# A change to a kernel

A Trainium2 kernel in raw Bass. Each change is traced through the code before it is run; then its result is given, and at the end why.

## The inputs

From the reference program:

~~~python
D_MODEL = 1024
BATCH = 1
SEQ = 256
DEPTH = 1
PLE_DIM = 256
NORM_EPS = 1e-6
NEG_INF = -1e30
N_BRANCH = 4
BRANCH_WIDTH = D_MODEL // 2
ATTN_BLOCK = 128
SWA_HEADS = 8
SWA_KV_HEADS = 2
SWA_HEAD_DIM = 64
SWA_WINDOW = 128
HGRN_HEADS = 4
HGRN_KEY_DIM = 128
HGRN_VAL_DIM = 128
HGRN_CHUNK = 32
HGRN_MIN_F = 1e-6
NSA_HEADS = 8
NSA_KV_HEADS = 2
NSA_HEAD_DIM = 64
NSA_CMP_LEN = 32
NSA_CMP_STRIDE = 16
NSA_CMP_HIDDEN = 256
NSA_SEL_LEN = 64
NSA_TOP_N = 16
NSA_WINDOW = 512
NSA_FORCE_SCORE = 1e6
SSM_HEADS = 8
SSM_HEAD_DIM = 64
SSM_GROUPS = 2
SSM_STATE = 64
SSM_CONV = 4
SSM_CHUNK = 64
SSM_INNER = SSM_HEADS * SSM_HEAD_DIM
SSM_CONV_DIM = SSM_INNER + 2 * SSM_GROUPS * SSM_STATE
MOE_GROUPS = 4
MOE_EXPERTS_PER_GROUP = 8
MOE_EXPERTS = MOE_GROUPS * MOE_EXPERTS_PER_GROUP
MOE_TOP_K = 2
MOE_FF = D_MODEL // 4
IN_WIDTH = sum(w for _, w in IN_SPLITS)
kernel_name = 'hybrid_parallel_swa_hgrn2_nsa_ssd_hmoe'
~~~

The reference program's inputs, by name, type and shape:

~~~text
x: float32 [1, 256, 1024]
p: float32 [1, 1, 256, 256]
w_in: float32 [1, 1024, 9504]
g_mix: float32 [1, 1024]
attn_sinks: float32 [1, 8]
hgrn_lower_bounds: float32 [1, 512]
hgrn_norm_g: float32 [1, 512]
nsa_pos_k: float32 [1, 32, 64]
nsa_pos_v: float32 [1, 32, 64]
nsa_cmp_w1_k: float32 [1, 2048, 256]
nsa_cmp_w2_k: float32 [1, 256, 64]
nsa_cmp_w1_v: float32 [1, 2048, 256]
nsa_cmp_w2_v: float32 [1, 256, 64]
ssm_conv_w: float32 [1, 4, 768]
ssm_conv_b: float32 [1, 768]
ssm_dt_bias: float32 [1, 8]
ssm_A_log: float32 [1, 8]
ssm_D: float32 [1, 8]
ssm_norm_g: float32 [1, 512]
w_branch: float32 [1, 4, 512, 1024]
w_out: float32 [1, 1024, 1024]
g_ffn: float32 [1, 1024]
w_router_grp: float32 [1, 1024, 4]
w_router_exp: float32 [1, 1024, 32]
w_exp_gate: float32 [1, 32, 1024, 256]
w_exp_up: float32 [1, 32, 1024, 256]
w_exp_down: float32 [1, 32, 256, 1024]
g_ple: float32 [1, 1024]
w_ple_gate: float32 [1, 1024, 1024]
w_ple_proj: float32 [1, 256, 1024]
g_final: float32 [1024]
~~~

## The kernel

This version passes the check below. Parts that the changes do not touch are left out, as marked.

~~~python
from contextlib import ExitStack
import concourse.bass as bass
import numpy as np
from concourse import mybir
F32 = mybir.dt.float32
ALU = mybir.AluOpType
ACT = mybir.ActivationFunctionType
X = mybir.AxisListType.X
P = 128
T = 256
QT = T // P
D = 1024
KD = D // P
HEADS, HD = 8, 64
CMP_LEN, CMP_STRIDE = 32, 16
N_CMP = (T - CMP_LEN) // CMP_STRIDE + 1
CMP_PAIRS = CMP_LEN // 2
# ... lines 18 to 23 stand in the diff
NEG = -1e30
GELU_A, GELU_B = 0.7978845608028654, 0.044715
# ... lines 26 to 38 stand in the diff
    i, j = np.arange(P)[:, None], np.arange(P)[None, :]
    c[:, C_ID:C_ID + P] = i == j
# ... lines 41 to 53 left out
    c[:, C_IOTA:C_BIAS] = np.arange(EXPERTS)[None, :]
    for h in range(HEADS):
        at = C_BIAS + h * 3 * P
# ... lines 57 to 62 stand in the diff
        self.sem, self.n = sem, 0
    def on(self, ins):
        ins.then_inc(self.sem, 1)
        self.n += 1
        return self.n
def hybrid_layer(nc, a):
    ctx = ExitStack()
    with ctx:
        def sb(name, n):
            return ctx.enter_context(nc.sbuf_tensor("s_" + name, [P, n], F32))
        def sem(name):
            return ctx.enter_context(nc.semaphore(name))
# ... lines 75 to 79 left out
        p_dram = a["p"][0, 0].rearrange("(q p) d -> p q d", p=P)
        ring = [sb(f"wslot{i}", SLOT) for i in range(SLOTS)]
# ... lines 82 to 88 stand in the diff
        q_swa, q_nsa = sb("q_swa", 1024), sb("q_nsa", 1024)
        kc_raw, vc_raw = sb("kc_raw", 512), sb("vc_raw", 512)
        gate_raw, dt_raw = sb("gate_raw", QT * 24), sb("dt_raw", QT * 8)
        z_seg = sb("z_seg", 1024)
        hq, hf, hi, hg = sb("hq", 1024), sb("hf", 1024), sb("hi", 1024), sb("hg", 1024)
# ... lines 94 to 99 stand in the diff
            v = small[:, so[0]:so[0] + n]
            so[0] += n
# ... lines 102 to 104 left out
        def wk(n, at=None):
# ... lines 106 to 111 left out
        ident = cst[:, C_ID:C_ID + P]
        tri64, blk64 = cst[:, C_TRI64:C_TRI64 + P], cst[:, C_BLK64:C_BLK64 + P]
        tri32 = cst[:, C_TRI32:C_TRI32 + P]
        cm32, cm64 = cst[:, C_CM32:C_CM32 + 4], cst[:, C_CM64:C_CM64 + 2]
        scan_keep = cst[:, C_SCAN:C_SCAN + T]
# ... lines 117 to 129 stand in the diff
        vcP = wk(480).rearrange("p (g l c) -> p g l c", g=2, l=CMP_PAIRS)
        hid = wk(256).rearrange("p (v h g c) -> p v h g c", v=2, h=2, g=2)
# ... lines 132 to 167 left out
        ps = ctx.enter_context(nc.psum_tensor("ps", [P, 8, 512], F32))
        ssq, ms, rms, rstd = sm(2), sm(2), sm(2), sm(2)
# ... lines 170 to 181 left out
        cdec = sm(16)
        sssq, sms, srms, srstd = sm(2), sm(2), sm(2), sm(2)
# ... lines 184 to 194 stand in the diff
        ld_x = [sem("ld_x0"), sem("ld_x1")]
        ld_moe, ld_p = sem("ld_moe"), sem("ld_p")
        ld_w = [sem(f"ld_w{i}") for i in range(SLOTS)]
        dve_step, act_step, pool_step = sem("dve_step"), sem("act_step"), sem("pool_step")
        ssq_done, ms_done, sqrt_done = sem("ssq_done"), sem("ms_done"), sem("sqrt_done")
        xn_done, xT_done, hT_done = sem("xn_done"), sem("xT_done"), sem("hT_done")
        vec_t, vec_ready, zeroed = sem("vec_t"), sem("vec_ready"), sem("zeroed")
        proj_done, seg_ready = sem("proj_done"), sem("seg_ready")
        scores_done, max_done, sink_ready = sem("scores_done"), sem("max_done"), sem("sink_ready")
        exp_done, prob_done = sem("exp_done"), sem("prob_done")
        pT_done, pT_copied, pv_done, y_copied = sem("pT_done"), sem("pT_copied"), sem("pv_done"), sem("y_copied")
        gate_tanh = sem("gate_tanh")
        cmp_in, cmp_hid, cmp_gel, cmp_tanh, cmp_hready = (
            sem("cmp_in"), sem("cmp_hid"), sem("cmp_gel"), sem("cmp_tanh"), sem("cmp_hready"))
        cmp_kv, cmp_kvc, cmp_sc, cmp_sub, cmp_exp, cmp_p, cmp_pT, cmp_pTc = (
            sem("cmp_kv"), sem("cmp_kvc"), sem("cmp_sc"), sem("cmp_sub"), sem("cmp_exp"), sem("cmp_p"),
            sem("cmp_pT"), sem("cmp_pTc"))
        h_arg, h_exp, h_f, h_log, hg_tanh = sem("h_arg"), sem("h_exp"), sem("h_f"), sem("h_log"), sem("hg_tanh")
        h_diff, h_e, h_ops = sem("h_diff"), sem("h_e"), sem("h_ops")
        h_A, h_Am, h_U, h_S, h_O, h_osb, h_iB, h_sq = (
            sem("h_A"), sem("h_Am"), sem("h_U"), sem("h_S"), sem("h_O"), sem("h_osb"), sem("h_iB"), sem("h_sq"))
        h_ms, h_rms, h_y, h_yT, h_yTc = sem("h_ms"), sem("h_rms"), sem("h_y"), sem("h_yT"), sem("h_yTc")
        dt_arg, dt_log, s_conv, s_tanh, s_silu = sem("dt_arg"), sem("dt_log"), sem("s_conv"), sem("s_tanh"), sem("s_silu")
        s_X, s_Xcopy, s_acs, s_dec, s_B, s_Larg, s_Lexp, s_L = (
            sem("s_X"), sem("s_Xcopy"), sem("s_acs"), sem("s_dec"), sem("s_B"), sem("s_Larg"), sem("s_Lexp"), sem("s_L"))
        s_Y, s_state, s_off, s_y, s_sq, s_ms, s_rms, s_n, s_yT, s_yTc = (
            sem("s_Y"), sem("s_state"), sem("s_off"), sem("s_y"), sem("s_sq"), sem("s_ms"), sem("s_rms"), sem("s_n"),
            sem("s_yT"), sem("s_yTc"))
# ... lines 223 to 230 stand in the diff
        def cols(c0, n):
            return [(0, KD * n, w_in[:, :, c0:c0 + n])]
        def pair_cols(c0):
            return [(g * HD, w_in[:, :, c0 + g * 256:c0 + (g + 1) * 256]) for g in range(2)]
        items = []
# ... lines 236 to 261 left out
        count = [0] * SLOTS
# ... lines 263 to 267 left out
        def arrived(eng, name):
            eng.wait_ge(ld_w[slot_of[name]], landed[name])
        GRP = []
        for half in range(2):
# ... lines 272 to 280 left out
        for half in range(2):
# ... lines 282 to 285 left out
        for nm in ("hi", "hg"):
            for q in range(2):
                GRP.append((nm, nm, 512, [("tokq", 0, 512, q)]))
        for k in range(3):
            GRP.append(("xbc", "xd", 776, [("feat", (2 * k + i) * P, P) for i in range(2)]))
# ... lines 291 to 303 stand in the diff
        gpen = rt[:, 104:112].rearrange("p (q n) -> p q n", q=2)
        iom = rt[:, 128:160]
        cand = rt[:, 160:224].rearrange("p (q n) -> p q n", q=2)
        vmask = rt[:, 224:288].rearrange("p (q n) -> p q n", q=2)
        oh1 = rt[:, 288:352].rearrange("p (q n) -> p q n", q=2)
        oh2 = rt[:, 352:416].rearrange("p (q n) -> p q n", q=2)
# ... lines 310 to 320 left out
        def _(sp):
            def load(i):
                name, parts, _, _ = items[i]
                if i >= SLOTS:
                    sp.wait_ge(items[i - SLOTS][2], items[i - SLOTS][3])
                for part in parts:
                    if part[0] in ("pairs", "plain"):
                        kind, width, (at, src) = part
                        wide = ring[i % SLOTS][:, 0:KD * width].rearrange("p (c n) -> p c n", c=KD)
                        if kind == "pairs":
                            for c in range(KD):
                                dst = wide[:, c, 0:512].rearrange("p (j h d) -> p j h d", j=4, h=2)[:, :, at // HD, :]
                                sp.dma_start(dst, src[:, c, :].rearrange("p (j d) -> p j d", j=4)).then_inc(ld_w[i % SLOTS], 16)
                        else:
                            sp.dma_start(wide[:, :, at:at + src.shape[2]], src).then_inc(ld_w[i % SLOTS], 16)
                        continue
                    at, n, src = part[:3]
                    p0 = part[3] if len(part) > 3 else 0
                    np_, c, w = src.shape
                    dst = ring[i % SLOTS][p0:p0 + np_, at:at + n].rearrange("p (c n) -> p c n", c=c)
                    sp.dma_start(dst, src).then_inc(ld_w[i % SLOTS], 16)
            def rows(at, src, n):
                sp.dma_start(vrows[at:at + n, :], src).then_inc(ld_vec, 16)
            for q in range(QT):
                sp.dma_start(xv[:, q, :], x_dram[:, q, :]).then_inc(ld_x[q], 16)
            sp.dma_start(cst[:, 0:C_BIAS], a["cst"][:, 0:C_BIAS]).then_inc(ld_cst, 16)
# ... lines 347 to 354 left out
            rows(V_PV, a["nsa_pos_v"][0].rearrange("(l m) d -> l (m d)", m=2), 16)
            load(0)
# ... lines 357 to 363 stand in the diff
                load(i)
            sp.wait_ge(s_yTc, 2)
# ... lines 366 to 400 stand in the diff
            sp.wait_ge(o_dma, 32)
        @block.tensor
        def _(pe):
            def mm(out, lhsT, rhs, start, stop):
                return pe.matmul(out, lhsT, rhs, start=start, stop=stop, skip_group_check=True)
            def norm_T(m):
                for k in range(4):
                    for i in range(2):
                        c = 2 * k + i
                        for q in range(QT):
                            pe.wait_ge(xn_done, 2 * m + q + 1)
                            src = xnv[:, q, c:D:KD] if m == 1 else xnv[:, q, c * P:(c + 1) * P]
# ... lines 413 to 416 left out
            pe.transpose(ps[:, 6, 0:V_ALL], vrows[0:V_ALL, :], ident[0:V_ALL, 0:V_ALL]).then_inc(vec_t, 1)
            norm_T(0)
            def project(g):
                name, it, width, parts = GRP[g]
                bank = g % 2
                arrived(pe, it)
                if g == 0:
                    pe.wait_ge(hT_done, 4)
# ... lines 425 to 427 left out
                at = 0
# ... lines 429 to 486 left out
            def compress_hidden():
                pe.wait_ge(cmp_in, 2)
                pe.wait_ge(y_copied, 2)
                for v, (it, src) in enumerate((("w1k", kcP), ("w1v", vcP))):
                    arrived(pe, it)
                    w = weights(it, CMP_PAIRS, 256)
                    for hc in range(2):
                        at = 256 + (v * 2 + hc) * 2 * N_CMP
# ... lines 495 to 638 left out
            def merge_gate(i):
                n, k = ORDER[i // 4], i % 4
                it = f"g{n}{k // 2}"
# ... lines 642 to 697 left out
            for q in range(QT):
                for dh in range(2):
                    arrived(pe, f"wo{dh}")
                    if q == 0 and dh == 0:
                        pe.wait_ge(u_done, 16)
                    w = weights(f"wo{dh}", KD, 512)
                    for c in range(KD):
                        last = mm(ps[:, 4 + 2 * q + dh, :], uT[:, c * T + q * P:c * T + (q + 1) * P], w[:, c, :],
# ... lines 706 to 712 stand in the diff
                for c in range(KD):
                    last = mm(ps[:, 4, 64 * q:64 * q + 36], hTv[:, c, q * P:(q + 1) * P], wrv[:, c, :], c == 0, c == KD - 1)
            last.then_inc(rt_done, 1)
            pe.wait_ge(ld_p, 16)
            for k in range(2):
                for q in range(QT):
# ... lines 719 to 770 stand in the diff
                    for c in range(2):
                        last = mm(ps[:, 4 + 2 * q + dh, :], pv_[:, c, q * P:(q + 1) * P], w[:, c, dh * 512:(dh + 1) * 512],
                                  c == 0, c == 1)
            last.then_inc(ple_p, 1)
            norm_T(2)
# ... lines 776 to 782 stand in the diff
                    last.then_inc(ple_g, 1)
        @block.scalar
        def _(act):
            cp, A = act.copy, act.activation
            def square_root(m):
                for q in range(QT):
                    if m == 0:
                        act.wait_ge(ld_x[q], 16)
# ... lines 791 to 797 stand in the diff
                for q in range(QT):
                    act.wait_ge(ms_done, 2 * m + q + 1)
                    act.sqrt(rms[:, q:q + 1], ms[:, q:q + 1]).then_inc(sqrt_done, 1)
            square_root(0)
            def evac(g):
# ... lines 803 to 805 left out
                if name in ("kv_swa", "kv_slc", "kv_win"):
# ... lines 807 to 810 left out
                    cp(t[:, 512:768], b[:, 256:512]).then_inc(seg_ready, 1)
# ... lines 812 to 819 left out
                dst = {0: q_swa[:, 0:512], 1: q_swa[:, 512:1024], 3: gate_raw[:, :], 4: z_seg[:, 0:512],
# ... lines 821 to 836 left out
            def y_tile(s):
                tile, _, closes = tile_of(s)
                if closes:
                    act.wait_ge(pv_done, s + 1)
                    dst = (yT_a if tile < 4 else yT_c)[:, (tile % 4) * T:(tile % 4 + 1) * T]
# ... lines 842 to 900 left out
            def ssd_exp(q):
                act.wait_ge(s_Larg, q + 1)
                for g in range(2):
                    for c in range(2):
                        t = S_CHUNK * (c + 1) - 1
                        src = ps[HD * g:HD * (g + 1), 4 + g, t:512:P]
# ... lines 907 to 909 left out
            for i in range(16):
# ... lines 911 to 927 left out
                if i == 7:
# ... lines 929 to 938 left out
                    A(sdec, sdec, ACT.Exp).then_inc(s_dec, 1)
# ... lines 940 to 957 left out
            A(gexp, gexp, ACT.Exp).then_inc(rt_exp, 1)
            act.wait_ge(rt_d, 1)
# ... lines 960 to 977 stand in the diff
                    act.wait_ge(ple_g, 2 * dh + q + 1)
                    A(gth[q][:, :], ps[:, 2 * q + dh, :], ACT.Tanh, scale=0.5).then_inc(ple_tanh, 1)
                if dh == 0:
# ... lines 981 to 983 left out
        def _(dve):
            step = Count(dve_step)
            def dep(ins):
                step.on(ins)
                dve.wait_ge(dve_step, step.n)
            tt, ts, stt, cp = dve.tensor_tensor, dve.tensor_scalar, dve.scalar_tensor_tensor, dve.tensor_copy
            def norm(m):
                for q in range(QT):
                    dve.wait_ge(ssq_done, 2 * m + q + 1)
                    ts(ms[:, q:q + 1], ssq[:, q:q + 1], 1.0 / D, EPS, ALU.mult, ALU.add).then_inc(ms_done, 1)
# ... lines 994 to 1006 stand in the diff
            dve.wait_ge(vec_t, 1)
            dep(cp(vec[:, :], ps[:, 6, 0:V_ALL]))
            to_hT(0, vec[:, V_GMIX:V_GMIX + 8])
            dve.wait_ge(ld_small, 16 * 4)
            dep(ts(nsinks, sinks, -1.0, None, ALU.mult))
            ts(vgh, vec[:, V_GH:V_GH + 4], 0.5, None, ALU.mult)
            def slot_max(s):
                _, _, _, j, br = SLOT_LIST[s]
                dve.wait_ge(scores_done, s + 1)
                if s == 0:
                    dve.wait_ge(ld_bias, 16)
# ... lines 1018 to 1069 left out
            def compress_max():
                dve.wait_ge(cmp_sc, 1)
                dep(tt(cs, ps[:, 7, 256:496].rearrange("p (h q c) -> p h q c", h=8, q=2), cbias, ALU.add))
                cv = cs.rearrange("p h q c -> p (h q) c")
                dep(dve.tensor_reduce(cmx, cv, X, ALU.max, negate=True))
                tt(cv, cv, cmx[:, :, None].to_broadcast([P, 16, N_CMP]), ALU.add).then_inc(cmp_sub, 1)
            def compress_norm():
                dve.wait_ge(cmp_exp, 1)
                dve.wait_ge(zeroed, 1)
                cv = cs.rearrange("p h q c -> p (h q) c")
# ... lines 1080 to 1136 left out
            def hgrn_ops(h):
# ... lines 1138 to 1146 left out
                half = lambda v: v.rearrange("p (c a) -> p c a", c=H_NC)[:, :, 0:H_CHUNK // 2]
# ... lines 1148 to 1283 left out
            for i in range(16):
# ... lines 1285 to 1296 left out
                if i == 5:
# ... lines 1298 to 1302 left out
                    ts(dtm, dtr, 0.0, None, ALU.max).then_inc(dt_arg, 1)
# ... lines 1304 to 1314 left out
                if i == 10:
                    ssd_y(1)
                    dve.wait_ge(s_sq, 2)
                    ts(sms, sssq, 1.0 / 512, EPS, ALU.mult, ALU.add).then_inc(s_ms, 1)
# ... lines 1319 to 1327 left out
            for n in range(4):
                dve.wait_ge(wo_done, n + 1)
# ... lines 1330 to 1338 stand in the diff
            L4, L32 = lv[:, :, 0:4], lv[:, :, 4:36]
            def b3(v, n):
                return v[:, :, None].to_broadcast([P, 2, n])
            def first_max(out, vals, top, n):
                dep(tt(cand[:, :, 0:n], vals, b3(top, n), ALU.is_equal))
# ... lines 1344 to 1352 left out
            dep(tt(v4, L32.rearrange("p q (g e) -> p q g e", g=GROUPS), goh[:, :, :, None].to_broadcast([P, 2, GROUPS, EPG]), ALU.mult))
            dep(tt(v4, v4, gpen[:, :, :, None].to_broadcast([P, 2, GROUPS, EPG]), ALU.add))
            dep(dve.tensor_reduce(m1, vmask, X, ALU.max))
            first_max(oh1, vmask, m1, EXPERTS)
            dep(stt(vmask, oh1, -3e30, vmask, ALU.mult, ALU.add))
# ... lines 1358 to 1363 stand in the diff
            dve.wait_ge(rt_e, 1)
            dep(ts(w1, e21, 1.0, None, ALU.add))
            dep(dve.reciprocal(w1, w1))
            dep(tt(w1, w1, gw, ALU.mult))
            dep(tt(w2, w1, e21, ALU.mult))
# ... lines 1369 to 1401 stand in the diff
            for dh in range(2):
                for q in range(QT):
                    dve.wait_ge(ple_tanh, 2 * dh + q + 1)
# ... lines 1405 to 1407 left out
                    stt(c, b, 0.5, c, ALU.mult, ALU.add).then_inc(x4_done, 1)
# ... lines 1409 to 1453 left out
~~~

## The check

Each version is built for the chip and then run in the instruction-level simulator with its race detector on. The run must end, and the outputs must be finite and agree with the reference within bounds. A version can fail by a data race, a semaphore race, a deadlock, NaN or inf, wrong values, a read of memory that it has not written, or a refusal by the build. The simulator fills memory that was never written with NaN and refuses most reads of bytes that still belong to an earlier tile.

## Change 1, to the kernel above

~~~diff
--- before.py
+++ after.py
@@ -18,6 +18,9 @@
 H_HEADS, H_CHUNK, H_NC = 4, 32, T // 32
 S_CHUNK = 64
 GROUPS, EXPERTS, FF = 4, 32, 256
+CAP = 32
+QUADS = EXPERTS // 4
+MAX_OVER = 2 * T // (CAP + 1)
 EPG = EXPERTS // GROUPS
 PLE = 256
 EPS = 1e-6
@@ -26,13 +29,15 @@
 SWA_Q, SWA_KV, H_Q, H_F, H_I, H_G, NSA_Q = 0, 512, 768, 1280, 1792, 2304, 2816
 NSA_KV, NSA_GATE, SSM_Z, SSM_X, SSM_DT, MERGE = 3328, 4096, 4120, 4632, 5400, 5408
 SLOTS = 3
+SLOT_E = 3 * KD * FF
 SLOT = KD * 776
 C_ID, C_TRI64, C_BLK64, C_TRI32 = 0, 128, 256, 384
 C_CM32, C_CM64, C_SCAN, C_CBIAS = 512, 516, 518, 774
 C_CVALID = C_CBIAS + HEADS * QT * N_CMP
 C_IOTA = C_CVALID + QT * N_CMP
 C_BIAS = C_IOTA + EXPERTS
-C_ALL = C_BIAS + HEADS * 3 * P
+C_MOE = C_BIAS + HEADS * 3 * P
+C_ALL = C_MOE + 2 * P
 V_GMIX, V_GPLE, V_GH, V_GS, V_CB, V_CW, V_LB, V_PK, V_PV, V_ALL = 0, 8, 16, 20, 24, 30, 54, 58, 74, 90
 def shape_constants():
     c = np.zeros((P, C_ALL), np.float32)
@@ -57,6 +62,8 @@
         c[:, at:at + P] = np.where(j <= i, -slopes[h] * (i - j), NEG)
         c[:, at + P:at + 2 * P] = np.where(j > i, -slopes[h] * (i - j + P), NEG)
         c[:, at + 2 * P:at + 3 * P] = -slopes[h] * (i - j + P)
+    c[:, C_MOE:C_MOE + P] = i < j
+    c[:, C_MOE + P:C_ALL] = 1.0
     return c
 class Count:
     def __init__(self, sem):
@@ -82,7 +89,7 @@
         x = sb("x", QT * D)
         xn = sb("xn", QT * D)
         hT = sb("hT", KD * T)
-        cst = sb("cst", C_ALL)
+        cst = sb("cst", C_MOE)
         vrows = sb("vrows", P)
         vec = sb("vec", V_ALL)
         kv_swa, kv_slc, kv_win = sb("kv_swa", 768), sb("kv_slc", 768), sb("kv_win", 768)
@@ -94,6 +101,7 @@
         xbc = sb("xbc", 1536)
         yT_a, yT_c = sb("yT_a", 1024), sb("yT_c", 1024)
         small = sb("small", 512)
+        over = ctx.enter_context(nc.sbuf_tensor("s_over", [P, 16], mybir.dt.int32))
         work = sb("work", 8064)
         so = [0]
         def sm(n):
@@ -117,13 +125,13 @@
         cbias = cst[:, C_CBIAS:C_CVALID].rearrange("p (h q c) -> p h q c", h=HEADS, q=QT)
         cvalid = cst[:, C_CVALID:C_IOTA].rearrange("p (q c) -> p q c", q=QT)
         iota = cst[:, C_IOTA:C_BIAS]
-        bias = cst[:, C_BIAS:C_ALL].rearrange("p (g j b k) -> p g j b k", g=2, j=4, b=3)
+        bias = cst[:, C_BIAS:C_MOE].rearrange("p (g j b k) -> p g j b k", g=2, j=4, b=3)
         xv = x[:, :].rearrange("p (q d) -> p q d", q=QT)
         xnv = xn[:, :].rearrange("p (q d) -> p q d", q=QT)
         hTv = hT[:, :].rearrange("p (c t) -> p c t", c=KD)
         yT_b, yT_d = q_swa, q_nsa
         uT = cst[:, C_BIAS:C_BIAS + KD * T]
-        spare = cst[:, C_BIAS + KD * T:C_ALL]
+        spare = cst[:, C_BIAS + KD * T:C_MOE]
         sc = wk(768, 0).rearrange("p (u k) -> p u k", u=2)
         pT = wk(768).rearrange("p (u k) -> p u k", u=2)
         kcP = wk(480).rearrange("p (g l c) -> p g l c", g=2, l=CMP_PAIRS)
@@ -184,11 +192,18 @@
         assert so[0] <= 512, so[0]
         comb = z_seg[:, 0:QT * EXPERTS]
         wr = hq[:, 0:KD * 36]
-        actT = [hf[:, 0:512], hf[:, 512:1024]]
-        sil = [hi[:, 0:512], hi[:, 512:1024]]
+        gffn = hi[:, :]
+        ys = hi[:, :]
+        sil = [hf[:, 0:64], hf[:, 64:128]]
+        actT = [hf[:, 128:192], hf[:, 192:256]]
+        strict, ones = kv_slc[:, 0:P], kv_slc[:, P:2 * P]
+        gath = work[:, SLOT_E:SLOT_E + 1024].rearrange("p (c s) -> p c s", c=KD)
+        onehot = work[:, SLOT_E + 1024:SLOT_E + 1280]
+        onehot_w = work[:, SLOT_E + 1280:SLOT_E + 1536]
+        scat = work[:, SLOT_E + 1536:SLOT_E + 1792].rearrange("p (q t) -> p q t", q=QT)
+        f_sil, f_act = q_swa[:, 512:1024], q_nsa[:, 512:1024]
         rt = hg[:, :]
         gf = xbc[:, 0:1024]
-        gffn = z_seg[:, 64:72]
         pT_ple = q_nsa[:, 0:512]
         p_tok = q_swa[:, 0:512]
         ld_cmp, ld_vec, ld_cst, ld_bias, ld_small = sem("ld_cmp"), sem("ld_vec"), sem("ld_cst"), sem("ld_bias"), sem("ld_small")
@@ -223,8 +238,15 @@
         g_done, g_tanh, yp_done, u_done = sem("g_done"), sem("g_tanh"), sem("yp_done"), sem("u_done")
         wo_done, x2_done = sem("wo_done"), sem("x2_done")
         rt_done, rt_sub, rt_exp, rt_d, rt_e = sem("rt_done"), sem("rt_sub"), sem("rt_exp"), sem("rt_d"), sem("rt_e")
-        gu_done, silu_done, act_done, down_done, acc_free = (
-            sem("gu_done"), sem("silu_done"), sem("act_done"), sem("down_done"), sem("acc_free"))
+        gu_done, silu_done, act_done, down_done, sc_done, acc_done = (
+            sem("gu_done"), sem("silu_done"), sem("act_done"), sem("down_done"), sem("sc_done"), sem("acc_done"))
+        m_mask, m_pos, m_S, m_Sw, m_G, m_Gc, m_ST, m_STc, m_y = (
+            sem("m_mask"), sem("m_pos"), sem("m_S"), sem("m_Sw"), sem("m_G"), sem("m_Gc"), sem("m_ST"), sem("m_STc"),
+            sem("m_y"))
+        ld_e = [sem(f"ld_e{i}") for i in range(4)]
+        over_ready, ld_f, f_gu, f_silu, f_act_done, f_down, f_acc = (
+            sem("over_ready"), sem("ld_f"), sem("f_gu"), sem("f_silu"), sem("f_act"), sem("f_down"), sem("f_acc"))
+        x3_done = sem("x3_done")
         ple_T, ple_Tc, ple_p, ple_g, ple_tanh, x4_done = (
             sem("ple_T"), sem("ple_Tc"), sem("ple_p"), sem("ple_g"), sem("ple_tanh"), sem("x4_done"))
         out_done, o_dma = sem("out_done"), sem("o_dma")
@@ -291,13 +313,14 @@
         GRP.append(("dt", "xd", 776, [("tok", 768, 8)]))
         NG = len(GRP)
         assert NG == 24
-        def e_slot(e):
-            return (len(items) + e) % SLOTS
-        def e_landed(e):
-            return count[e_slot(e)] + 48 * (e // SLOTS + 1)
-        ple_slot = [e_slot(EXPERTS + k) for k in range(3)]
-        ple_landed = [e_landed(EXPERTS + k) - 32 for k in range(3)]
+        e_slot = [ring[(len(items) + k) % SLOTS] for k in range(SLOTS)] + [work]
         lg = rt[:, 0:72]
+        mask = rt[:, 416:480].rearrange("p (q n) -> p q n", q=2)
+        nmask = rt[:, 480:544].rearrange("p (q n) -> p q n", q=2)
+        posm = rt[:, 544:616].rearrange("p (q n) -> p q n", q=2)
+        comb_over = rt[:, 616:680].rearrange("p (q n) -> p q n", q=2)
+        cnt, isover, rank, over_f = rt[:, 680:712], rt[:, 712:744], rt[:, 744:776], rt[:, 776:792]
+        pick = q_swa[:, 512:512 + MAX_OVER * EXPERTS].rearrange("p (k e) -> p k e", k=MAX_OVER)
         gexp, gm, m1, m2, mn = rt[:, 72:80], rt[:, 80:82], rt[:, 82:84], rt[:, 84:86], rt[:, 86:88]
         gw, e21, w1, w2 = rt[:, 88:90], rt[:, 90:92], rt[:, 92:94], rt[:, 94:96]
         goh = rt[:, 96:104].rearrange("p (q n) -> p q n", q=2)
@@ -357,7 +380,7 @@
             for dst, src in ((sinks, "attn_sinks"), (alog, "ssm_A_log"), (dtb, "ssm_dt_bias"), (dskip, "ssm_D")):
                 sp.dma_start(dst, a[src][0].partition_broadcast(P)).then_inc(ld_small, 16)
             load(1)
-            sp.dma_start(cst[:, C_BIAS:C_ALL], a["cst"][:, C_BIAS:C_ALL]).then_inc(ld_bias, 16)
+            sp.dma_start(cst[:, C_BIAS:C_MOE], a["cst"][:, C_BIAS:C_MOE]).then_inc(ld_bias, 16)
             sp.dma_start(w2k, a["nsa_cmp_w2_k"][0].rearrange("(c p) d -> p c d", p=P)).then_inc(ld_cmp, 16)
             sp.dma_start(w2v, a["nsa_cmp_w2_v"][0].rearrange("(c p) d -> p c d", p=P)).then_inc(ld_cmp, 16)
             for i in range(2, len(items)):
@@ -366,35 +389,41 @@
             wrv = wr.rearrange("p (c n) -> p c n", c=KD)
             sp.dma_start(wrv[:, :, 0:GROUPS], a["w_router_grp"][0].rearrange("(p c) n -> p c n", c=KD)).then_inc(ld_moe, 16)
             sp.dma_start(wrv[:, :, GROUPS:36], a["w_router_exp"][0].rearrange("(p c) n -> p c n", c=KD)).then_inc(ld_moe, 16)
-            sp.dma_start(gffn, a["g_ffn"][0].rearrange("(p c) -> p c", c=KD)).then_inc(ld_moe, 16)
+            sp.dma_start(gffn, a["g_ffn"][0].partition_broadcast(P)).then_inc(ld_moe, 16)
+            sp.dma_start(kv_slc[:, 0:2 * P], a["cst"][:, C_MOE:C_ALL]).then_inc(ld_moe, 16)
             sp.dma_start(gf, a["g_final"].partition_broadcast(P)).then_inc(ld_moe, 16)
             sp.wait_ge(yp_done, 16)
             sp.dma_start(p_tok.rearrange("p (q n) -> p q n", q=2), p_dram).then_inc(ld_p, 16)
-            def load_expert(e, slot):
-                dst = ring[slot]
-                for at, src in ((0, w_gate), (2048, w_up), (4096, w_down)):
-                    sp.dma_start(dst[:, at:at + 2048], src[e]).then_inc(ld_w[slot], 16)
             w_gate = a["w_exp_gate"][0].rearrange("e (p c) n -> e p (c n)", c=KD)
             w_up = a["w_exp_up"][0].rearrange("e (p c) n -> e p (c n)", c=KD)
             w_down = a["w_exp_down"][0].rearrange("e (p c) n -> e p (c n)", c=2)
-            for e in range(SLOTS):
-                before = items[len(items) - SLOTS + e]
+            def load_expert(e, slot, arrived):
+                for at, src in ((0, w_gate), (2048, w_up), (4096, w_down)):
+                    sp.dma_start(slot[:, at:at + 2048], src[e]).then_inc(arrived, 16)
+            load_expert(3, e_slot[3], ld_e[3])
+            for k in range(SLOTS):
+                before = items[len(items) - SLOTS + k]
                 sp.wait_ge(before[2], before[3])
-                load_expert(e, e_slot(e))
-            with sp.Fori(0, 9) as it:
-                for k in range(SLOTS):
-                    sp.wait_ge(down_done, it * SLOTS + (k + 1))
-                    load_expert(bass.ds(it * SLOTS + (k + SLOTS), 1), e_slot(k))
-            for e in (30, 31):
-                sp.wait_ge(down_done, e - 2)
-                load_expert(e, e_slot(e))
+                load_expert(k, e_slot[k], ld_e[k])
+            with sp.Fori(1, QUADS) as it:
+                for k in range(4):
+                    sp.wait_ge(down_done, it * 4 + (k - 3))
+                    load_expert(bass.ds(it * 4 + k, 1), e_slot[k], ld_e[k])
             wp = a["w_ple_proj"][0].rearrange("(c p) n -> p c n", p=P)
             wg = a["w_ple_gate"][0].rearrange("(c p) n -> p c n", p=P)
             for k, src in enumerate((wp, wg[:, :, 0:512], wg[:, :, 512:1024])):
-                sp.wait_ge(down_done, 30 + k)
+                sp.wait_ge(down_done, EXPERTS - 3 + k)
                 n = src.shape[1] * src.shape[2]
-                sp.dma_start(ring[ple_slot[k]][:, 0:n].rearrange("p (c n) -> p c n", c=src.shape[1]), src)\
-                  .then_inc(ld_w[ple_slot[k]], 16)
+                sp.dma_start(e_slot[k][:, 0:n].rearrange("p (c n) -> p c n", c=src.shape[1]), src).then_inc(ld_e[k], 16)
+            sp.wait_ge(down_done, EXPERTS)
+            sp.wait_ge(over_ready, 1)
+            n_over = sp.value_load(over[0:1, 15:16], min_val=0, max_val=MAX_OVER)
+            with sp.If(n_over > 0):
+                with sp.Fori(0, MAX_OVER) as it:
+                    with sp.If(n_over > it):
+                        sp.wait_ge(f_acc, it + 1)
+                        e = sp.value_load(over[0:1, bass.ds(it, 1)], min_val=0, max_val=EXPERTS - 1)
+                        load_expert(bass.ds(e, 1), e_slot[3], ld_f)
             for q in range(QT):
                 sp.wait_ge(out_done, q + 1)
                 sp.dma_start(out_dram[:, q, :], xnv[:, q, :]).then_inc(o_dma, 16)
@@ -706,7 +735,7 @@
                                   c == 0, c == KD - 1)
                     last.then_inc(wo_done, 1)
             norm_T(1)
-            pe.wait_ge(ld_moe, 16 * 4)
+            pe.wait_ge(ld_moe, 16 * 5)
             pe.wait_ge(hT_done, 8)
             wrv = wr.rearrange("p (c n) -> p c n", c=KD)
             for q in range(QT):
@@ -719,52 +748,119 @@
                     last = pe.transpose(ps[:, 5, (2 * k + q) * P:(2 * k + q + 1) * P],
                                         p_tok[:, q * PLE + k * P:q * PLE + (k + 1) * P], ident)
             last.then_inc(ple_T, 1)
-            def gate_up(e, slot, sets, ready):
-                ready(e)
-                w = ring[slot]
+            pe.wait_ge(m_mask, 1)
+            mm(ps[:, 4, 0:32], strict, mask[:, 0, :], True, True)
+            mm(ps[:, 4, 32:64], strict, mask[:, 1, :], True, False)
+            mm(ps[:, 4, 32:64], ones, mask[:, 0, :], False, True)
+            mm(ps[:, 4, 64:96], ones, mask[:, 0, :], True, False)
+            mm(ps[:, 4, 64:96], ones, mask[:, 1, :], False, True).then_inc(m_pos, 1)
+            def gather(k, first=False):
+                pe.wait_ge(m_S, k + 1)
+                if not first:
+                    pe.wait_ge(m_Gc, k)
+                for c in range(KD):
+                    for q in range(QT):
+                        last = mm(ps[:, 4 + c // 4, (c % 4) * P:(c % 4 + 1) * P], xnv[:, q, c:D:KD],
+                                  onehot[:, q * P:(q + 1) * P], q == 0, q == 1)
+                last.then_inc(m_G, 1)
+            def scatter_matrix(k, first=False):
+                pe.wait_ge(m_Sw, k + 1)
+                if not first:
+                    pe.wait_ge(acc_done, k * 2)
+                for q in range(QT):
+                    last = pe.transpose(ps[:, 6, q * P:(q + 1) * P], onehot_w[:, q * P:(q + 1) * P], ident)
+                last.then_inc(m_ST, 1)
+            def gate_up(it, i, first=False):
+                pe.wait_ge(ld_e[i], it * 48 + 48)
+                if i == 0:
+                    pe.wait_ge(m_Gc, it + 1)
+                if not (first and i < 2):
+                    pe.wait_ge(act_done, it * 4 + (i - 1))
+                w = e_slot[i]
                 for b in range(2):
                     wv = w[:, b * 2048:(b + 1) * 2048].rearrange("p (c n) -> p c n", c=KD)
                     for j in range(2):
+                        at = b * 64 + j * 32
                         for c in range(KD):
-                            last = mm(ps[:, 2 * sets + b, j * T:(j + 1) * T], wv[:, c, j:FF:2], hTv[:, c, :],
+                            last = mm(ps[:, i % 2, at:at + CAP], wv[:, c, j:FF:2], gath[:, c, CAP * i:CAP * (i + 1)],
                                       c == 0, c == KD - 1)
                 last.then_inc(gu_done, 1)
-            def down(e, slot, sets):
-                pe.wait_ge(act_done, e + 1)
-                pe.wait_ge(acc_free, e + 1)
-                wv = ring[slot][:, 4096:6144].rearrange("p (j n) -> p j n", j=2)
-                av = actT[sets].rearrange("p (j t) -> p j t", j=2)
-                for q in range(QT):
-                    for dh in range(2):
-                        for j in range(2):
-                            last = mm(ps[:, 4 + 2 * q + dh, :], av[:, j, q * P:(q + 1) * P],
-                                      wv[:, j, dh * 512:(dh + 1) * 512], j == 0, j == 1)
+            def down(it, i):
+                pe.wait_ge(act_done, it * 4 + (i + 1))
+                wv = e_slot[i][:, 4096:6144].rearrange("p (j n) -> p j n", j=2)
+                for dh in range(2):
+                    for j in range(2):
+                        last = mm(ps[CAP * i:CAP * (i + 1), 2 + dh, :], actT[i % 2][:, j * CAP:(j + 1) * CAP],
+                                  wv[:, j, dh * 512:(dh + 1) * 512], j == 0, j == 1)
                 last.then_inc(down_done, 1)
-            def first(e):
-                pe.wait_ge(ld_w[e_slot(e)], e_landed(e))
-            gate_up(0, e_slot(0), 0, first)
-            with pe.Fori(0, 5) as it:
-                for k in range(6):
-                    def ready(e, k=k):
-                        n = k + 1
-                        pe.wait_ge(ld_w[e_slot(n)], it * 96 + e_landed(n))
-                        if n >= 2:
-                            pe.wait_ge(act_done, it * 6 + (n - 1))
-                        else:
-                            pe.wait_ge(acc_free, it * 6 + 1)
-                    gate_up(None, e_slot(k + 1), (k + 1) % 2, ready)
-                    down(it * 6 + k, e_slot(k), k % 2)
-            def last_ready(e):
-                pe.wait_ge(ld_w[e_slot(e)], e_landed(e))
-                pe.wait_ge(act_done, e - 1)
-            gate_up(31, e_slot(31), 1, last_ready)
-            down(30, e_slot(30), 0)
-            down(31, e_slot(31), 1)
-            arrived_ple = lambda k: pe.wait_ge(ld_w[ple_slot[k]], ple_landed[k])
+            def scatter(k, q):
+                if q == 0:
+                    pe.wait_ge(m_y, k + 1)
+                    pe.wait_ge(m_STc, k + 1)
+                else:
+                    pe.wait_ge(acc_done, k * 2 + 1)
+                for dh in range(2):
+                    last = mm(ps[:, 6 + dh, :], scat[:, q, :], ys[:, dh * 512:(dh + 1) * 512], True, True)
+                last.then_inc(sc_done, 1)
+            pe.wait_ge(ple_Tc, 1)
+            gather(0, first=True)
+            gate_up(0, 0, first=True)
+            gate_up(0, 1, first=True)
+            down(0, 0)
+            gate_up(0, 2)
+            down(0, 1)
+            gate_up(0, 3)
+            gather(1)
+            scatter_matrix(0, first=True)
+            down(0, 2)
+            def group(it, last_group=False):
+                gate_up(it, 0)
+                down(it - 1, 3)
+                gate_up(it, 1)
+                scatter(it - 1, 0)
+                down(it, 0)
+                gate_up(it, 2)
+                scatter(it - 1, 1)
+                down(it, 1)
+                gate_up(it, 3)
+                if not last_group:
+                    gather(it + 1)
+                scatter_matrix(it)
+                down(it, 2)
+            with pe.Fori(1, QUADS - 1) as it:
+                group(it)
+            group(QUADS - 1, last_group=True)
+            down(QUADS - 1, 3)
+            scatter(QUADS - 1, 0)
+            scatter(QUADS - 1, 1)
+            pe.wait_ge(over_ready, 1)
+            n_over = pe.value_load(over[0:1, 15:16], min_val=0, max_val=MAX_OVER)
+            with pe.If(n_over > 0):
+                with pe.Fori(0, MAX_OVER) as it:
+                    with pe.If(n_over > it):
+                        pe.wait_ge(ld_f, it * 48 + 48)
+                        for b in range(2):
+                            wv = e_slot[3][:, b * 2048:(b + 1) * 2048].rearrange("p (c n) -> p c n", c=KD)
+                            for j in range(2):
+                                for c in range(KD):
+                                    last = mm(ps[:, b, j * T:(j + 1) * T], wv[:, c, j:FF:2], hTv[:, c, :],
+                                              c == 0, c == KD - 1)
+                        last.then_inc(f_gu, 1)
+                        pe.wait_ge(f_act_done, it + 1)
+                        wv = e_slot[3][:, 4096:6144].rearrange("p (j n) -> p j n", j=2)
+                        av = f_act.rearrange("p (j t) -> p j t", j=2)
+                        for q in range(QT):
+                            for dh in range(2):
+                                for j in range(2):
+                                    last = mm(ps[:, 4 + 2 * q + dh, :], av[:, j, q * P:(q + 1) * P],
+                                              wv[:, j, dh * 512:(dh + 1) * 512], j == 0, j == 1)
+                        last.then_inc(f_down, 1)
+            def arrived_ple(k):
+                pe.wait_ge(ld_e[k], 48 * QUADS + 16)
             arrived_ple(0)
             pe.wait_ge(ple_Tc, 1)
-            pe.wait_ge(acc_free, 33)
-            w = ring[ple_slot[0]][:, 0:2048].rearrange("p (c n) -> p c n", c=2)
+            pe.wait_ge(x3_done, 1)
+            w = e_slot[0][:, 0:2048].rearrange("p (c n) -> p c n", c=2)
             pv_ = pT_ple.rearrange("p (c t) -> p c t", c=2)
             for q in range(QT):
                 for dh in range(2):
@@ -776,7 +872,7 @@
             pe.wait_ge(hT_done, 12)
             for dh in range(2):
                 arrived_ple(1 + dh)
-                w = ring[ple_slot[1 + dh]][:, 0:4096].rearrange("p (c n) -> p c n", c=KD)
+                w = e_slot[1 + dh][:, 0:4096].rearrange("p (c n) -> p c n", c=KD)
                 for q in range(QT):
                     for c in range(KD):
                         last = mm(ps[:, 2 * q + dh, :], hTv[:, c, q * P:(q + 1) * P], w[:, c, :], c == 0, c == KD - 1)
@@ -791,7 +887,7 @@
                     elif m == 1:
                         act.wait_ge(x2_done, 2 * (q + 1))
                     elif m == 2:
-                        act.wait_ge(acc_free, 33)
+                        act.wait_ge(x3_done, 1)
                     else:
                         act.wait_ge(x4_done, 4)
                     A(xnv[:, q, :], xv[:, q, :], ACT.Square, accum_out=ssq[:, q:q + 1]).then_inc(ssq_done, 1)
@@ -960,18 +1056,41 @@
             A(e21, e21, ACT.Exp).then_inc(rt_e, 1)
             act.wait_ge(ple_T, 1)
             cp(pT_ple, ps[:, 5, :]).then_inc(ple_Tc, 1)
-            def silu(e, b, waits):
-                waits()
-                A(sil[b], ps[:, 2 * b, :], ACT.Silu).then_inc(silu_done, 1)
-            def silu_ready(e, used):
-                act.wait_ge(gu_done, e)
-                if used is not None:
-                    act.wait_ge(act_done, used)
-            silu(0, 0, lambda: silu_ready(1, None))
-            silu(1, 1, lambda: silu_ready(2, None))
-            with act.Fori(1, 16) as it:
-                for k in range(2):
-                    silu(None, k, lambda k=k: silu_ready(it * 2 + (k + 1), it * 2 + (k - 1)))
+            def tokens(k):
+                act.wait_ge(m_G, k + 1)
+                for half in range(2):
+                    last = cp(gath[:, 4 * half:4 * half + 4, :], ps[:, 4 + half, :].rearrange("p (c s) -> p c s", c=4))
+                last.then_inc(m_Gc, 1)
+            def outputs(k):
+                act.wait_ge(down_done, k * 4 + 4)
+                for dh in range(2):
+                    last = cp(ys[:, dh * 512:(dh + 1) * 512], ps[:, 2 + dh, :])
+                last.then_inc(m_y, 1)
+            def silu(it, i):
+                act.wait_ge(gu_done, it * 4 + (i + 1))
+                A(sil[i % 2], ps[:, i % 2, 0:64], ACT.Silu).then_inc(silu_done, 1)
+            tokens(0)
+            for i in range(4):
+                silu(0, i)
+            tokens(1)
+            def group(it, last_group=False):
+                silu(it, 0)
+                outputs(it - 1)
+                for i in range(1, 4):
+                    silu(it, i)
+                if not last_group:
+                    tokens(it + 1)
+            with act.Fori(1, QUADS - 1) as it:
+                group(it)
+            group(QUADS - 1, last_group=True)
+            outputs(QUADS - 1)
+            act.wait_ge(over_ready, 1)
+            n_over = act.value_load(over[0:1, 15:16], min_val=0, max_val=MAX_OVER)
+            with act.If(n_over > 0):
+                with act.Fori(0, MAX_OVER) as it:
+                    with act.If(n_over > it):
+                        act.wait_ge(f_gu, it + 1)
+                        A(f_sil, ps[:, 0, :], ACT.Silu).then_inc(f_silu, 1)
             square_root(2)
             for dh in range(2):
                 for q in range(QT):
@@ -994,13 +1113,18 @@
                 for q in range(QT):
                     dve.wait_ge(sqrt_done, 2 * m + q + 1)
                     dep(dve.reciprocal(rstd[:, q:q + 1], rms[:, q:q + 1]))
-                    if m < 3:
+                    if m == 1:
+                        stt(xnv[:, q, :], xv[:, q, :], rstd[:, q:q + 1], gffn, ALU.mult, ALU.mult).then_inc(xn_done, 1)
+                    elif m < 3:
                         ts(xnv[:, q, :], xv[:, q, :], rstd[:, q:q + 1], None, ALU.mult).then_inc(xn_done, 1)
                     else:
                         stt(xnv[:, q, :], xv[:, q, :], rstd[:, q:q + 1], gf, ALU.mult, ALU.mult).then_inc(out_done, 1)
             def to_hT(m, gain):
                 for k in range(4):
                     dve.wait_ge(xT_done, 4 * m + k + 1)
+                    if gain is None:
+                        cp(hTv[:, 2 * k:2 * k + 2, :], ps[:, k, :].rearrange("p (c t) -> p c t", c=2)).then_inc(hT_done, 1)
+                        continue
                     tt(hTv[:, 2 * k:2 * k + 2, :], ps[:, k, :].rearrange("p (c t) -> p c t", c=2),
                        gain[:, 2 * k:2 * k + 2, None].to_broadcast([P, 2, T]), ALU.mult).then_inc(hT_done, 1)
             norm(0)
@@ -1330,9 +1454,9 @@
                 c = x[:, n * 512:(n + 1) * 512]
                 stt(c, ps[:, 4 + n, :], 0.5, c, ALU.mult, ALU.add).then_inc(x2_done, 1)
             dve.wait_ge(x2_done, 4)
+            dve.wait_ge(ld_moe, 16 * 5)
             norm(1)
-            dve.wait_ge(ld_moe, 16 * 4)
-            to_hT(1, gffn)
+            to_hT(1, None)
             dve.wait_ge(rt_done, 1)
             lv = lg.rearrange("p (q n) -> p q n", q=2)
             dep(cp(lv, ps[:, 4, 0:128].rearrange("p (q n) -> p q n", q=2)[:, :, 0:36]))
@@ -1358,6 +1482,9 @@
             dep(dve.tensor_reduce(m2, vmask, X, ALU.max))
             tt(e21, m2, m1, ALU.subtract).then_inc(rt_d, 1)
             first_max(oh2, vmask, m2, EXPERTS)
+            tt(mask, oh1, oh2, ALU.add).then_inc(m_mask, 1)
+            dve.wait_ge(m_mask, 1)
+            dep(ts(nmask, mask, -1000.0, 1000.0, ALU.mult, ALU.add))
             dve.wait_ge(rt_exp, 1)
             dep(dve.tensor_reduce(gw, gexp.rearrange("p (q n) -> p q n", q=2), X, ALU.add))
             dep(dve.reciprocal(gw, gw))
@@ -1369,33 +1496,83 @@
             dep(tt(oh1, oh1, b3(w1, EXPERTS), ALU.mult))
             dep(tt(oh2, oh2, b3(w2, EXPERTS), ALU.mult))
             cv = comb.rearrange("p (q e) -> p q e", q=2)
-            tt(cv, oh1, oh2, ALU.add).then_inc(acc_free, 1)
-            def expert_act(b, wait):
-                wait()
-                tt(actT[b], sil[b], ps[:, 2 * b + 1, :], ALU.mult).then_inc(act_done, 1)
-            def accumulate(e, w, wait):
-                wait()
-                for q in range(QT):
-                    for dh in range(2):
-                        c = xv[:, q, dh * 512:(dh + 1) * 512]
-                        last = stt(c, ps[:, 4 + 2 * q + dh, :], w(q), c, ALU.mult, ALU.add)
-                last.then_inc(acc_free, 1)
-            def at(sem_, v):
-                return lambda: dve.wait_ge(sem_, v)
-            def acc_wait(v):
-                def f():
-                    dve.wait_ge(down_done, v)
-                    dve.wait_ge(acc_free, v)
-                return f
-            expert_act(0, at(silu_done, 1))
-            with dve.Fori(0, 15) as it:
-                for k in range(2):
-                    expert_act((k + 1) % 2, at(silu_done, it * 2 + (k + 2)))
-                    accumulate(None, lambda q, k=k: cv[:, q, bass.ds(it * 2 + k, 1)], acc_wait(it * 2 + (k + 1)))
-            expert_act(1, at(silu_done, 32))
-            for e in (30, 31):
-                accumulate(e, lambda q, e=e: cv[:, q, e:e + 1], acc_wait(e + 1))
-            dve.wait_ge(acc_free, 33)
+            dep(tt(cv, oh1, oh2, ALU.add))
+            dve.wait_ge(m_pos, 1)
+            dve.memset(posm[:, :, EXPERTS:36], 1000.0)
+            dep(tt(posm[:, :, 0:EXPERTS], ps[:, 4, 0:64].rearrange("p (q e) -> p q e", q=2), nmask, ALU.add))
+            dep(cp(cnt, ps[:, 4, 64:96]))
+            def one_hot(k, first=False):
+                if not first:
+                    dve.wait_ge(m_G, k)
+                    dve.wait_ge(m_Sw, k)
+                out = onehot.rearrange("p (q i s) -> p q i s", q=2, i=4)
+                tt(out, iota[:, None, None, :].to_broadcast([P, 2, 4, CAP]),
+                   posm[:, :, bass.ds(k * 4, 4), None].to_broadcast([P, 2, 4, CAP]), ALU.is_equal).then_inc(m_S, 1)
+            def one_hot_weights(k):
+                dve.wait_ge(m_S, k + 1)
+                tt(onehot_w.rearrange("p (q i s) -> p q i s", q=2, i=4), onehot.rearrange("p (q i s) -> p q i s", q=2, i=4),
+                   cv[:, :, bass.ds(k * 4, 4), None].to_broadcast([P, 2, 4, CAP]), ALU.mult).then_inc(m_Sw, 1)
+            def copy_scatter_matrix(k):
+                dve.wait_ge(m_ST, k + 1)
+                cp(scat, ps[:, 6, 0:256].rearrange("p (q t) -> p q t", q=2)).then_inc(m_STc, 1)
+            def expert_act(it, i):
+                dve.wait_ge(silu_done, it * 4 + (i + 1))
+                tt(actT[i % 2], sil[i % 2], ps[:, i % 2, 64:128], ALU.mult).then_inc(act_done, 1)
+            def accumulate(k, q):
+                dve.wait_ge(sc_done, k * 2 + (q + 1))
+                c = xv[:, q, :].rearrange("p (a n) -> p a n", a=2)
+                tt(c, c, ps[:, 6:8, :], ALU.add).then_inc(acc_done, 1)
+            one_hot(0, first=True)
+            one_hot_weights(0)
+            one_hot(1)
+            dep(stt(comb_over, posm[:, :, 0:EXPERTS], float(CAP), cv, ALU.is_ge, ALU.mult))
+            dep(ts(isover, cnt, float(CAP), None, ALU.is_gt))
+            dep(dve.tensor_tensor_scan(rank, ones[:, 0:EXPERTS], isover, 0.0, ALU.mult, ALU.add))
+            dep(tt(pick, rank[:, None, :].to_broadcast([P, MAX_OVER, EXPERTS]),
+                   iota[:, 1:MAX_OVER + 1, None].to_broadcast([P, MAX_OVER, EXPERTS]), ALU.is_equal))
+            dep(tt(pick, pick, isover[:, None, :].to_broadcast([P, MAX_OVER, EXPERTS]), ALU.mult))
+            dep(tt(pick, pick, iota[:, None, :].to_broadcast([P, MAX_OVER, EXPERTS]), ALU.mult))
+            dve.tensor_reduce(over_f[:, 0:MAX_OVER], pick, X, ALU.add)
+            dep(cp(over_f[:, 15:16], rank[:, EXPERTS - 1:EXPERTS]))
+            cp(over[:, :], over_f).then_inc(over_ready, 1)
+            for i in range(4):
+                expert_act(0, i)
+            copy_scatter_matrix(0)
+            one_hot_weights(1)
+            one_hot(2)
+            def group(it, last_group=False):
+                expert_act(it, 0)
+                expert_act(it, 1)
+                accumulate(it - 1, 0)
+                expert_act(it, 2)
+                accumulate(it - 1, 1)
+                expert_act(it, 3)
+                copy_scatter_matrix(it)
+                if not last_group:
+                    one_hot_weights(it + 1)
+                    one_hot(it + 2)
+            with dve.Fori(1, QUADS - 1) as it:
+                group(it)
+            group(QUADS - 1, last_group=True)
+            accumulate(QUADS - 1, 0)
+            accumulate(QUADS - 1, 1)
+            dve.wait_ge(over_ready, 1)
+            dve.memset(over_f[:, 0:1], 0.0).then_inc(f_acc, 1)
+            n_over = dve.value_load(over[0:1, 15:16], min_val=0, max_val=MAX_OVER)
+            with dve.If(n_over > 0):
+                with dve.Fori(0, MAX_OVER) as it:
+                    with dve.If(n_over > it):
+                        e = dve.value_load(over[0:1, bass.ds(it, 1)], min_val=0, max_val=EXPERTS - 1)
+                        dve.wait_ge(f_silu, it + 1)
+                        tt(f_act, f_sil, ps[:, 1, :], ALU.mult).then_inc(f_act_done, 1)
+                        dve.wait_ge(f_down, it + 1)
+                        dve.wait_ge(f_acc, it + 1)
+                        for q in range(QT):
+                            for dh in range(2):
+                                c = xv[:, q, dh * 512:(dh + 1) * 512]
+                                last = stt(c, ps[:, 4 + 2 * q + dh, :], comb_over[:, q, bass.ds(e, 1)], c, ALU.mult, ALU.add)
+                        last.then_inc(f_acc, 1)
+            dve.memset(over_f[:, 1:2], 0.0).then_inc(x3_done, 1)
             norm(2)
             to_hT(2, vec[:, V_GPLE:V_GPLE + 8])
             dve.wait_ge(ple_p, 1)
~~~

### Trace

1. Hunks in order.
   - Constants: `CAP = 32`, `QUADS = 8`, `MAX_OVER = 512 // 33 = 15`, `SLOT_E = 6144`, and 256 constant columns from `C_MOE`.
   - SBUF views: `gffn` and `ys` in `hi`; `sil` and `actT` in `hf`; `strict` and `ones` in `kv_slc`; gather and scatter operands in `work`; `over` as int32.
   - Semaphores: the `m_*`, `f_*` and `ld_e` sets, plus `sc_done`, `acc_done`, `over_ready`, `ld_f`, `x3_done`. `acc_free` goes.
   - `e_slot` becomes three ring slots plus `work`; new `rt` views; `pick` in `q_swa`.
   - SP: fifth `ld_moe` load, expert loads four deep, overflow loads.
   - PE: positions, gather, gate/up, down, scatter, overflow.
   - ACT: `tokens`, `outputs`, `silu`, overflow.
   - DVE: `norm(1)` applies `gffn`; routing, one-hots, accumulation, overflow.

2. Space and bounds. `cst` stays at 4148 columns because `C_MOE` equals the old `C_ALL`. The only growth is `over`, 64 bytes. The printed buffers sum to 51,854 floats, 207,416 bytes, plus 64. Against about 208 KiB that leaves about 5,300. Any tensor in the omitted lines was already there, so the true total cannot be formed. `work` is used to 6144+1792 = 7936 of 8064. `rt` reaches 792 of 1024. `pick` reaches 512+480 = 992. A ring slot has 6208 columns against 6144.

3. Are the new constants present before use? `ld_moe` receives two router loads, `gffn`, the `kv_slc` pair and `gf`: five DMAs, 80. PE and DVE wait `16 * 5`, DVE before `norm(1)`. These DMAs follow `sp.wait_ge(s_yTc, 2)`. The last readers of `hi` and `kv_slc` stand in omitted lines. The same wait already guards overwriting `hq`, and by then SSD output has replaced `q_nsa` through `yT_d`, so attention scores are past. Nothing printed contradicts the reuse.

4. Layout. The expert gate and up weights use `(p c) n`, so partition p, chunk c is feature 8p+c. `xnv[:, q, c:D:KD]` gives the same order, in both `gather` and `norm_T(1)`. Because `norm(1)` multiplies by the broadcast `gffn`, `to_hT(1, None)` needs no gain. The values agree.

5. Positions. `strict` is i<j, so the product counts earlier tokens; q=1 adds `ones` times `mask[:, 0, :]`. The three column ranges of bank 4 open one after another, each finished before the next start. The Trainium skill (PSUM) says a start clears the whole bank's bits over the written quadrants; no unfinished group exists then. `nmask` is 0 for chosen, 1000 otherwise. Is bank 4 free again for `gather(0)`? `dep(cp(cnt, ...))` precedes `m_S`, and PE waits `m_S >= 1`.

6. One-hot range. DVE's last loop trip is it=6: `one_hot(8)` reads `posm` columns 32:36. Who writes them? `dve.memset(posm[:, :, EXPERTS:36], 1000.0)`, followed by waited DVE instructions. The end is exactly 36. It waits `m_G >= 8` and `m_Sw >= 8`; both gather(7) and weights(7) exist, in group 6. No gather reads its result.

7. PE pipeline, n = 4it+i. Order: gu0 gu1 d0 gu2 d1 gu3 gather1 SM0 d2, then gu4 d3 gu5 scatter(0,0) d4 gu6 scatter(0,1) d5 gu7 gather2 SM1 d6. `gate_up` n waits `act_done >= n-1`, so act n-2 has released its bank. Act n writes `actT[n%2]` after `silu_done`, which follows gu n, which follows d(n-2) on PE. `sil` is protected by the same `act_done`. Each quadrant of banks 2 and 3 is rewritten from d4 on; scatter(0,0) before it waited `m_y >= 1`, so ACT had read them. The output starts are 0, 32, 64, 96, legal column tiles by the Trainium skill (TensorE).

8. Can this cycle deadlock? Trip it=1: gu4 needs `m_Gc >= 2` from `tokens(1)` and `act_done >= 3`; d3 needs 4, supplied by DVE's prologue. ACT then does silu4, `outputs(0)` on `down_done >= 4`, silu5. PE's scatter(0,0) needs `m_STc >= 1`, given in the prologue. DVE does act4, act5, accumulate(0,0), act6. d4 needs 5, gu6 needs 5, scatter(0,1) needs `acc_done >= 1`, d5 and gu7 need 6. gather(2) needs `m_S >= 3` from `one_hot(2)`; SM1 needs `m_Sw >= 2` and `acc_done >= 2`; d6 needs 7. All are supplied ahead. Trip 4 shifts by 12. The last group skips gather and one-hots on all three engines together, and d31 and scatters 7 follow.

9. Banks 6 and 7, `scat`, `ys`, `gath`. `scatter_matrix(k)` waits `acc_done >= 2k`, so accumulation has left bank 6 and old `scat` is consumed. `scatter(k,0)` waits `m_STc >= k+1`. `outputs(k)` waits d(4k+3), after scatter(k-1,1). `tokens(k)` waits a gather issued after the prior gu3. The read of `x` in accumulate(k,0) after accumulate(k-1,0) is ordered through `acc_done`, PE and `sc_done`. No gap.

10. Loads. Trip it, k waits `down_done >= 4it+k-3`, exactly the previous user of slot k. `ld_e[i]` is waited at 48it+48, all bytes issued by then. PLE loads wait 29, 30, 31 for slots 0, 1, 2, and PE waits 48·8+16 = 400. Their counts close.

11. First load into `work`: `load_expert(3, e_slot[3], ld_e[3])` follows only `yp_done >= 16`. Could DVE or ACT still read merge temporaries in `work`? PE's last projection says nothing about the DVE step after it. Where `gth` lives is omitted. `spare`, 1024 columns beside `uT`, fits two 512-column buffers, yet its use is not printed. This remains open.

12. Overflow. `rank` is a running sum of `isover`; `pick` compares with 1..15 and sums expert indices; at most 15 experts can hold 33 of 512 assignments. `comb_over` keeps weights with position at least 32, so capped and overflow parts partition the tokens. `over` is fully written before `over_ready`: reduce fills 0:15, copy fills 15. DVE waits `over_ready` before clearing `over_f`. The reduce has no wait of its own, but a later waited DVE copy on the strict FIFO precedes the reader.

13. Overflow trip 0: SP waits `down_done >= 32` and `f_acc >= 1`; `ld_f` reaches 48; banks 0, 1, 4 to 7 are free because `f_acc` follows both last accumulations. Each next trip waits `f_acc` it+1. With n_over = 0 all four engines skip together. ACT has no `x` read until `x3_done`, raised after all `x` writes. `norm_T(2)` reuses banks 2 and 3 after ACT's `outputs(7)`, through `ssq_done` and `xn_done`. `pick` and `f_sil` overlap, but ACT waits `over_ready`.

14. Weighing. No printed line yields a certain fault. The riskiest new access is the expert load into `work`, whose closing line is not printed; the riskiest traced one is the transpose into bank 6, closed by `pe.wait_ge(acc_done, k * 2)`. If the version fails, a data race on reused SBUF is likeliest. The forecast is a pass.

Verdict before the run: it passes the check (chance of passing: 76 in 100).

### Result

The version passed the check.

## Why change 1 passed

A near version failed with a data race:

~~~text
PsumBankConflict: PSUM bank conflict (core 0): PE WRITE(ps) and the earlier Activation READ(ps) both use PSUM bank 5, partitions 0-31, and nothing orders them: the earlier instruction is Activation instruction #193 and engine PE is only synchronized with Activation instructions through #192.
Prior Instruction I-2862 : ACT TensorCopy wait:S[ple_T]>=1 out=[dt.float32@s_q_nsa_set:[[1024, 128], [1, 512]]] in=[dt.float32@ps_set+2560:[[4096, 128], [1, 512]]]  update:S[ple_Tc]++1
[cut]
~~~

From that version to this one:

~~~diff
--- before.py
+++ after.py
@@ -803,4 +803,5 @@
                     last = mm(ps[:, 6 + dh, :], scat[:, q, :], ys[:, dh * 512:(dh + 1) * 512], True, True)
                 last.then_inc(sc_done, 1)
+            pe.wait_ge(ple_Tc, 1)
             gather(0, first=True)
             gate_up(0, 0, first=True)
@@ -1501,5 +1502,8 @@
             dep(tt(posm[:, :, 0:EXPERTS], ps[:, 4, 0:64].rearrange("p (q e) -> p q e", q=2), nmask, ALU.add))
             dep(cp(cnt, ps[:, 4, 64:96]))
-            def one_hot(k):
+            def one_hot(k, first=False):
+                if not first:
+                    dve.wait_ge(m_G, k)
+                    dve.wait_ge(m_Sw, k)
                 out = onehot.rearrange("p (q i s) -> p q i s", q=2, i=4)
                 tt(out, iota[:, None, None, :].to_broadcast([P, 2, 4, CAP]),
@@ -1519,7 +1523,6 @@
                 c = xv[:, q, :].rearrange("p (a n) -> p a n", a=2)
                 tt(c, c, ps[:, 6:8, :], ALU.add).then_inc(acc_done, 1)
-            one_hot(0)
+            one_hot(0, first=True)
             one_hot_weights(0)
-            dve.wait_ge(m_G, 1)
             one_hot(1)
             dep(stt(comb_over, posm[:, :, 0:EXPERTS], float(CAP), cv, ALU.is_ge, ALU.mult))
@@ -1537,5 +1540,4 @@
             copy_scatter_matrix(0)
             one_hot_weights(1)
-            dve.wait_ge(m_G, 2)
             one_hot(2)
             def group(it, last_group=False):
@@ -1549,5 +1551,4 @@
                 if not last_group:
                     one_hot_weights(it + 1)
-                    dve.wait_ge(m_G, it + 2)
                     one_hot(it + 2)
             with dve.Fori(1, QUADS - 1) as it:
@@ -1572,5 +1573,5 @@
                                 last = stt(c, ps[:, 4 + 2 * q + dh, :], comb_over[:, q, bass.ds(e, 1)], c, ALU.mult, ALU.add)
                         last.then_inc(f_acc, 1)
-            dve.memset(over_f[:, 0:1], 0.0).then_inc(x3_done, 1)
+            dve.memset(over_f[:, 1:2], 0.0).then_inc(x3_done, 1)
             norm(2)
             to_hT(2, vec[:, V_GPLE:V_GPLE + 8])
~~~

The easiest place to break was PSUM bank 5 between the routing and the first gather. PE transposes `p_tok` into `ps[:, 5, ...]`, and ACT empties it with `cp(pT_ple, ps[:, 5, :]).then_inc(ple_Tc, 1)`. `gather` writes `ps[:, 4 + c // 4, ...]`, so c = 4 to 7 lands in bank 5. Its own wait, `m_S >= 1`, comes from DVE. That chain covers ACT only as far as DVE's `rt_e` wait, and the bank 5 copy comes after the `rt_e` exponential on ACT.

This version puts `pe.wait_ge(ple_Tc, 1)` before `gather(0, first=True)`. The near version had no such wait there; its wait before the PLE projection comes far too late. Its message names the ACT copy from `ps_set+2560` (5 × 512) into `s_q_nsa_set`, update `ple_Tc`, as instruction #193, with PE synchronized only through #192. Instruction #192 is likely the `rt_e` exponential. The PE instruction is cut from the message; it is likely a `gather(0)` matmul.

The rule comes from the message and the Trainium skill (PSUM): two engines on one bank and quadrant must be ordered, and the hardware does not arbitrate. The pipeline's other reuses close through signals such as `gu_done`, `silu_done`, `act_done`, `m_y`, `m_ST`, `m_STc`, `acc_done`, `down_done`, `m_Gc`, `m_G` and `m_Sw`. The chip behaviour is not run.

The trace in hindsight. Steps 7 to 10 decided it by closing the pipeline's banks, slots and counts, and they recount correctly. The gap is an omission: step 5 asks only about bank 4 before `gather(0)`, although c = 4 to 7 write bank 5, and no step mentions the `ple_Tc` wait. Step 14 named bank 6 as the riskiest traced access instead. Steps 3 and 11 rested on left-out lines; the pass settles for the simulator the reuse of `hi`, `kv_slc` and `work`, and step 2's open space total is settled by the build.

To carry over. When a new PE phase writes PSUM banks that another engine emptied for an unrelated branch, list every bank its index expression reaches and find, for each, a wait that covers that engine's last read, since a wait on a third engine may stop one instruction short.
